# A change to a kernel

A Trainium2 kernel in raw Bass. Each change is traced through the code before it is run; then its result is given, and at the end why.

## The inputs

From the reference program:

~~~python
D_MODEL = 1024
BATCH = 1
SEQ = 512
DEPTH = 2
CHUNK = 64
N_A_LAYERS = DEPTH // 2
N_B_LAYERS = DEPTH - N_A_LAYERS
SSM_EXPAND = 2
D_INNER = SSM_EXPAND * D_MODEL
SSM_HEAD_DIM = 64
SSM_HEADS = D_INNER // SSM_HEAD_DIM
SSM_GROUPS = 8
SSM_HEADS_PER_GROUP = SSM_HEADS // SSM_GROUPS
D_STATE = 128
D_CONV = 4
CONV_DIM = D_INNER + 2 * SSM_GROUPS * D_STATE
D_IN_PROJ = 2 * D_INNER + 2 * SSM_GROUPS * D_STATE + SSM_HEADS
DT_MIN = 1e-3
DT_MAX = 1e-1
SB_HEADS = 16
SB_HEAD_DIM = D_MODEL // SB_HEADS
SB_WIDTH = SB_HEADS * SB_HEAD_DIM
Q_BLOCK = 128
D_FF = 4 * D_MODEL
DEEPNORM_ALPHA = (2 * DEPTH) ** 0.25
DEEPNORM_BETA = (8 * DEPTH) ** -0.25
LN_EPS = 1e-5
RMS_EPS = 1e-5
DEPTH_2 = 1
HEAD_DIM = 64
RWKV_HEADS = 8
RWKV_WIDTH = RWKV_HEADS * HEAD_DIM
ATT_HEADS = 8
ATT_WIDTH = ATT_HEADS * HEAD_DIM
IDX_HEADS = 8
IDX_DIM = 64
DECAY_RANK = 64
AAA_RANK = 64
GATE_RANK = 128
MAX_TOPK = 256
ROPE_THETA = 10000.0
D_FF_2 = ((8 * D_MODEL // 3 + 255) // 256) * 256
def setup_inputs(seed=0):
    out = dict(first_inputs(seed))
    for name, value in second_inputs(seed + 1).items():
        if name != "x":
            out[name + "_2"] = value
    return out
def setup_inputs(seed=0):
    import zlib
    import numpy as np
    out = dict(_drawn_inputs(seed))
    spreads = {}
    factors = {'ssm_conv_b': 2.854, 'k_k_2': 46.237, 'k_a_2': 2.833, 'lnx_g_2': 3.516, 'lnx_b_2': 24.234}
    for name, (base, spread) in spreads.items():
        noise = np.random.default_rng([zlib.crc32(name.encode()), seed]).standard_normal(out[name].shape)
        drawn = base * np.exp(spread * noise) if base else spread * noise
        out[name] = __import__('jax').numpy.asarray(drawn.astype(out[name].dtype))
    for name, factor in factors.items():
        out[name] = (out[name] * factor).astype(out[name].dtype)
    return out
~~~

## The kernel

This version passes the check below. Parts that the changes do not touch are left out, as marked.

~~~python
import itertools
import math
from contextlib import ExitStack
from dataclasses import dataclass
import numpy as np
import concourse.bass as bass
from concourse import mybir
F32 = mybir.dt.float32
F32R = mybir.dt.float32r
ALU = mybir.AluOpType
ACT = mybir.ActivationFunctionType
AX_X = mybir.AxisListType.X
P = 128
SEQ = 512
# ... lines 15 to 30 left out
SSM_HEADS = D_INNER // 64
SSM_GROUPS = 8
HPG = SSM_HEADS // SSM_GROUPS
# ... lines 34 to 43 left out
IDXW = 512 + 64 + 8
D_FF2 = 2816
TOPK = 128
NHEAD = 8
NHP = NHEAD // 2
DECAY_UNIT = math.exp(-0.5)
# ... lines 50 to 55 stand in the diff
    half = HD // 2
    inv = (np.float32(1.0) / (np.float32(10000.0) ** (np.arange(half, dtype=np.float32) * np.float32(2.0) / np.float32(HD)))).astype(np.float32)
    ang = (np.arange(SEQ, dtype=np.float32)[:, None] * inv[None, :]).astype(np.float32)
    return np.concatenate([np.cos(ang), np.sin(ang)], axis=1).astype(np.float32)
class Split:
    def __init__(self, high, low):
        self.high, self.low = high, low
class Gemm:
    def __init__(self, kit, w, k_tiles, c0, cols, feature, k_from=0, banks=BANKS, apart=1, shift=0,
                 by_tile=False):
        self.kit, self.feature, self.banks, self.apart = kit, feature, banks, apart
# ... lines 67 to 83 left out
    def bank(self, n):
        return (self.tile0 - self.phase0 + n + self.shift) % self.banks * self.apart
    def tensor(self, pe, x, after=None, norm=None):
        kit = self.kit
        i, tile = self.chunk0, self.tile0
        for j, (n, blocks) in enumerate(self.parts):
# ... lines 90 to 97 left out
            for _ in self.part(pe, x, i, tile, n, blocks):
# ... lines 99 to 103 left out
    def part(self, pe, x, i, tile, n, blocks):
        kit = self.kit
        tiles, rows = -(-n // P) if self.feature else NT, min(P, n) if self.feature else P
        order = [(b, m) for m in range(tiles) for b in range(len(blocks))] if self.by_tile else \
            [(b, m) for b in range(len(blocks)) for m in range(tiles)]
        for b, m in order:
            k0, nk = blocks[b]
            w = kit.split_ring[(i + b) % SPLIT]
            t = tile + m
            if m == 0:
                pe.wait_ge(kit.chunk_split, i + b + 1)
            if b == 0 and t - self.phase0 >= self.banks:
                pe.wait_ge(kit.tile_free, t - self.banks + 1)
            out = kit.psum[0:rows, self.bank(t - self.tile0), 0:WIDE if self.feature else n]
            for k in range(nk):
                xk = x(k0 + k)
                pairs = ((w.high, xk.high), (w.low, xk.high), (w.high, xk.low))
                for q, (wp, xp) in enumerate(pairs):
                    first = b == 0 and k == 0 and q == 0
                    last = b == len(blocks) - 1 and k == nk - 1 and q == 2
                    if self.feature:
                        mm = pe.matmul(out, wp[:, k, m * P:m * P + rows], xp, start=first, stop=last)
                    else:
                        mm = pe.matmul(out, xp[:, m * P:(m + 1) * P], wp[:, k, 0:n], start=first, stop=last)
            if b == len(blocks) - 1:
                mm.then_inc(kit.tile_ready, 1)
            elif m == tiles - 1:
                mm.then_inc(kit.part_used, 1)
            yield
# ... lines 133 to 139 left out
        kit = self.kit
# ... lines 141 to 167 left out
    def halves(self, pe, x, n, blocks, norm):
        kit = self.kit
        half = SEQ // 2
        for s in range(2):
            norm.wait_read(pe, 2 * s + 1)
            cols = slice(s * half, (s + 1) * half)
            for b, (k0, nk) in enumerate(blocks):
# ... lines 175 to 178 left out
                for m in range(n // P):
# ... lines 180 to 183 left out
                    for k in range(nk):
                        xk = x(k0 + k)
                        for q, (wp, xp) in enumerate(((w.high, xk.high), (w.low, xk.high), (w.high, xk.low))):
                            first = b == 0 and k == 0 and q == 0
                            last = b == len(blocks) - 1 and k == nk - 1 and q == 2
                            mm = pe.matmul(out, wp[:, k, m * P:(m + 1) * P], xp[:, cols], start=first, stop=last,
                                           skip_group_check=True)
# ... lines 191 to 204 left out
class Project:
    def __init__(self, kit, w, k_tiles, k_from=0, by_column=None):
        self.kit, self.by_column = kit, by_column
# ... lines 208 to 228 left out
    def bank(self, i):
        return (self.tile0 - self.phase0 + i) % BANKS
    def products(self, pe, x, i, k0, nk, t, n, first, last):
        kit = self.kit
# ... lines 233 to 244 left out
    def tensor(self, pe, x, before=None, norm=None):
        kit = self.kit
# ... lines 247 to 298 left out
class Chain:
    def __init__(self, eng, sem):
        self.eng, self.sem, self.n = eng, sem, 0
    def __call__(self, ins):
        self.n += 1
        ins.then_inc(self.sem, 1)
        self.eng.wait_ge(self.sem, self.n)
    def mark(self, ins):
        self.n += 1
        ins.then_inc(self.sem, 1)
# ... lines 309 to 311 left out
class Kit:
# ... lines 313 to 315 left out
        self.psum = self.tensor_psum("psum", [P, BANKS, WIDE])
# ... lines 317 to 336 left out
    def split_chunks(self, pool, upto):
        for i in range(self.split_done, min(upto, len(self.chunks))):
            _, _, nk, _, n = self.chunks[i]
# ... lines 340 to 343 left out
            pool.tensor_scalar(part.high[:, 0:nk, 0:n], raw, 1.0, 0.0, ALU.mult, ALU.add).then_inc(self.high_made, 1)
            pool.wait_ge(self.high_made, i + 1)
            for k in range(nk):
                low = pool.tensor_tensor(part.low[:, k, 0:n], raw[:, k, :], part.high[:, k, 0:n].bitcast(F32), ALU.subtract)
            low.then_inc(self.chunk_split, 1)
# ... lines 349 to 355 left out
    def sem(self, name):
        return self.ctx.enter_context(self.nc.semaphore(name))
def over(ap, n):
    return ap.unsqueeze(len(ap.shape)).broadcast_to(list(ap.shape) + [n])
def across(ap, n):
    return ap.unsqueeze(1).broadcast_to([ap.shape[0], n, ap.shape[1]])
# ... lines 362 to 369 left out
class Norm:
    def __init__(self, kit, m, gemm, alpha, mode, eps, gain=None, final=None):
        self.kit, self.m, self.gemm, self.alpha, self.mode, self.gain = kit, m, gemm, alpha, mode, gain
# ... lines 373 to 386 left out
    def turn(self, pe, t):
        pe.wait_ge(self.s_norm, self.tok0 + t + 1)
        for j in range(2):
            bank = self.gemm.bank(2 * t + j)
# ... lines 391 to 398 left out
    def low_parts(self, dve, t):
        m = self.m
        for j in range(2):
            dve.wait_ge(self.s_high, self.turn0 + 2 * t + j + 1)
            ps = self.turned(t, j)
            high, low = (x[:, 4 * j:4 * j + 4, t * P:(t + 1) * P] for x in (m.xin.high, m.xin.low))
            if not self.rms:
                dve.tensor_tensor(low, ps, high.bitcast(F32), ALU.subtract).then_inc(self.s_tf, 1)
            else:
                for q in range(4):
                    ins = dve.scalar_tensor_tensor(out=low[:, q], in0=ps[:, q], scalar=m.col(self.gain, 4 * j + q),
                                                   in1=high[:, q].bitcast(F32), op0=ALU.mult, op1=ALU.subtract)
                ins.then_inc(self.s_tf, 1)
# ... lines 412 to 437 left out
    def vector(self, dve):
        m = self.m
        step = self.kit.vector_chain(dve)
        for t in range(NT):
# ... lines 442 to 445 left out
            if self.mode in ("ln", "ln+rms"):
# ... lines 447 to 449 left out
                ins = dve.scalar_tensor_tensor(out=ht, in0=ht, scalar=r, in1=m.rows[:, 1, :], op0=ALU.mult, op1=ALU.add)
                if self.both:
# ... lines 452 to 457 left out
                    ins = dve.tensor_scalar(m.unit[:, t, :], ht, r, None, ALU.mult)
            elif self.mode == "rms":
                r = self.inverse(dve, step, t, 0)
                ins = dve.tensor_scalar(m.unit[:, t, :], ht, r, None, ALU.mult)
            else:
                r = self.inverse(dve, step, t, 0)
                ins = dve.scalar_tensor_tensor(out=ht, in0=ht, scalar=r, in1=m.rows[:, 0, :], op0=ALU.mult, op1=ALU.mult)
            ins.then_inc(self.s_norm, 1)
# ... lines 466 to 469 left out
    def scalar(self, act):
# ... lines 471 to 482 left out
        def high(t):
            if self.final is not None:
                return
            for j in range(2):
# ... lines 487 to 489 left out
                if not self.rms:
                    ins = act.activation(dst, ps, ACT.Copy)
                else:
                    for q in range(4):
                        ins = act.activation(dst[:, q], ps[:, q], ACT.Copy, scale=m.col(self.gain, 4 * j + q))
                ins.then_inc(self.s_high, 1)
# ... lines 496 to 502 left out
    def rows(self, act, gain, bias=None):
        act.dma_start(self.m.rows[:, 0, :], gain.partition_broadcast(P)).then_inc(self.s_rows, 16)
        if bias is not None:
            act.dma_start(self.m.rows[:, 1, :], bias.partition_broadcast(P)).then_inc(self.s_rows, 16)
def project_norm(nc, kit, m, w, k_tiles, x, alpha, tag, gain=None, mode="ln", eps="ln", late=False):
# ... lines 508 to 521 left out
    kit.norm = norm
    return tensor, vector, scalar, gpsimd
def cut_pair_masks(kit, m, pool):
    cut = Chain(pool, m.pair_masks_cut)
# ... lines 526 to 529 left out
        part = m.pair_mask[:, n, :].rearrange("p (q h r) -> p q h r", h=2, r=b)[:, :, half, :]
        lo = 0 if n == 0 else b
        cut(pool.memset(part, 1.0))
        cut(pool.affine_select(out=part, in_=part, compare_op=ALU.is_ge, fill=0.0, base=-lo,
                               pattern=[[-2 * b, P // (2 * b)], [0, b]], channel_multiplier=1))
        cut(pool.affine_select(out=part, in_=part, compare_op=ALU.is_ge, fill=0.0, base=lo + b - 1,
                               pattern=[[2 * b, P // (2 * b)], [0, b]], channel_multiplier=-1))
# ... lines 537 to 539 left out
def mlp(nc, kit, m, w1, w2, tag, mode="ln", eps="ln", gain=None):
# ... lines 541 to 543 left out
    before = kit.norm
# ... lines 545 to 556 left out
    def scalar(act):
        norm.rows(act, *m.ln_rows[tag])
        for n in range(2 * HALF):
# ... lines 560 to 564 left out
            act.activation(m.relu_tmp[:, n % 2, :], ps, ACT.Relu).then_inc(kit.tile_free, 1)
# ... lines 566 to 568 left out
            act.activation(m.hid.high[:, n % HALF, :], m.relu_tmp[:, n % 2, :], ACT.Square).then_inc(s_high, 1)
        norm.scalar(act)
    def vector(dve):
        step = kit.vector_chain(dve)
        for q in range(2):
            for n in range(q * HALF, (q + 1) * HALF):
# ... lines 575 to 579 left out
                dve.tensor_tensor(m.hid.low[:, n % HALF, :], sq, m.hid.high[:, n % HALF, :].bitcast(F32), ALU.subtract)\
# ... lines 581 to 586 left out
    kit.norm = norm
    return tensor, vector, scalar, gpsimd
def load_parameters(m, a, sp):
    at = 0
    for name, n in ROWS:
        sp.dma_start(m.par_rows[at:at + n, 0, :], a[name].rearrange("(r c) -> r c", c=P)).then_inc(m.parameter_rows_landed, 16)
        at += n
# ... lines 594 to 607 stand in the diff
@dataclass
class Inlet:
    gemm: object
    first: int
    conv: object
# ... lines 613 to 616 left out
def mamba_in(nc, kit, m, a):
# ... lines 618 to 622 left out
    kit.phase_tile0 = kit.tiles
# ... lines 624 to 640 left out
    PARAMETERS, TURNED_DT, SUMS = 2 * NT + 1, 2 * NT + 2, 2 * NT + 3
    LANDED = 16 * (len(ROWS) + 4)
    nrow = sum(n for _, n in ROWS)
# ... lines 644 to 647 left out
    def conv(dve, n):
# ... lines 649 to 655 left out
        step(dve.tensor_scalar(acc, ps, w[3], m.col("conv_b", n), ALU.mult, ALU.add))
# ... lines 657 to 659 left out
        dve.scalar_tensor_tensor(out=acc[:, 3:], in0=ps[:, :SEQ - 3], scalar=w[0], in1=acc[:, 3:],
                                 op0=ALU.mult, op1=ALU.add).then_inc(kit.tile_free, 1)
# ... lines 662 to 674 left out
    def tensor(pe):
# ... lines 676 to 679 left out
        def turn_x(n):
            t, feats, _ = x_block(n)
# ... lines 682 to 700 left out
        def decay_sums():
            pe.wait_ge(s_dt, DA)
            pe.wait_ge(m.constants_cut, CONSTANT_STEPS)
# ... lines 704 to 737 left out
    def vector(dve):
# ... lines 739 to 748 left out
        def time_steps():
            dve.wait_ge(s_xt, TURNED_DT)
            dve.tensor_tensor(m.dt_raw[:, :, :], kit.psum[:, 7, 0:P].rearrange("p (c h) -> p c h", c=NT),
                              across(m.head_rows[:, 0, :], NT), ALU.add).then_inc(s_dt, 1)
# ... lines 753 to 756 left out
            step(dve.scalar_tensor_tensor(out=m.dt[:, :, :], in0=m.dt_raw[:, :, :], scalar=0.0, in1=m.dt_abs[:, :, :],
                                          op0=ALU.max, op1=ALU.add))
            twice = m.da_twice.rearrange("p c (q h) -> p c q h", q=2)
            step.mark(dve.scalar_tensor_tensor(out=twice[:, :, 0, :], in0=m.dt[:, :, :], scalar=-1.0,
                                               in1=across(m.head_rows[:, 1, :], NT), op0=ALU.mult, op1=ALU.mult))
            step(dve.scalar_tensor_tensor(out=twice[:, :, 1, :], in0=m.dt[:, :, :], scalar=-1.0,
                                          in1=across(m.head_rows[:, 1, :], NT), op0=ALU.mult, op1=ALU.mult))
            dve.engine_nop().then_inc(s_dt, 1)
            dve.wait_ge(s_exp, SUMS_READ)
            w = m.wend[:, :, :].rearrange("p a b -> p (a b)")
# ... lines 767 to 769 left out
            low = m.sums_r[SSM_HEADS:2 * SSM_HEADS, :]
            dve.tensor_tensor(low, kit.psum[SSM_HEADS:2 * SSM_HEADS, 6, :], low.bitcast(F32), ALU.subtract)\
# ... lines 772 to 775 left out
            dve.tensor_tensor(m.wend[:, :, :], m.wend[:, :, :], m.dt[:, :, :], ALU.mult)
        dve.wait_ge(s_sel, 1)
        ident = m.ident[0:2 * SSM_HEADS, 0:2 * SSM_HEADS]
        dve.tensor_reduce(m.head_of_group, ident.rearrange("p (q r) -> p r q", r=HPG), AX_X, ALU.add)
        step(dve.tensor_reduce(m.group_twice, ident.rearrange("p (q r) -> p q r", r=HPG), AX_X, ALU.add))
        dve.tensor_tensor(m.group_r, m.group_twice[:, 0:SSM_GROUPS], m.group_twice[:, SSM_GROUPS:2 * SSM_GROUPS], ALU.add)
# ... lines 782 to 792 left out
    def scalar(act):
        def turned(n):
# ... lines 795 to 797 left out
            act.activation(dst, kit.psum[:, BK + n % 2, :].rearrange("p (c d) -> p c d", c=NT), ACT.Copy).then_inc(s_tf, 1)
        def time_steps():
            act.wait_ge(s_par, LANDED)
            act.activation(m.head_rows[:, 1, :], m.head_rows[:, 1, :], ACT.Exp).then_inc(s_exp, 1)
            g0.wait_free(act, NT - 1)
            act.activation(m.dt_rows, gd.wait_tile(act, 0)[0:SSM_HEADS, :], ACT.Copy).then_inc(kit.tile_free, 1)
            act.wait_ge(s_dt, ABS)
            act.activation(m.dt_abs[:, :, :], m.dt_abs[:, :, :], ACT.Exp, scale=-1.0).then_inc(s_exp, 1)
            act.wait_ge(s_exp, 2)
            act.activation(m.dt_abs[:, :, :], m.dt_abs[:, :, :], ACT.Ln, bias=m.one).then_inc(s_exp, 1)
            act.wait_ge(s_xt, SUMS)
            cs, end = kit.psum[:, 7, 0:P], kit.psum[:, 7, P:2 * P]
            act.activation(m.ncs[:, :, :].rearrange("p a b -> p (a b)"), cs, ACT.Copy, scale=-1.0)
            act.activation(m.ecs[:, :, :].rearrange("p a b -> p (a b)"), cs, ACT.Exp)
            act.activation(m.eend[:, :, :].rearrange("p a b -> p (a b)"), end, ACT.Exp).then_inc(s_exp, 1)
            act.activation(m.sums_r, kit.psum[0:2 * SSM_HEADS, 6, :], ACT.Copy).then_inc(s_exp, 1)
            act.wait_ge(s_dt, TO_END)
            act.activation(m.wend[:, :, :], m.wend[:, :, :], ACT.Exp).then_inc(s_exp, 1)
        for n in range(2 * NT):
            _, feats, cols = x_block(n)
            act.wait_ge(s_xt, n + 1)
            act.activation(m.xin.high[:, feats, cols], kit.psum[:, n % 4, :].rearrange("p (q c) -> p q c", q=4),
                           ACT.Copy).then_inc(s_xh, 1)
        act.wait_ge(s_xt, PARAMETERS)
        act.activation(m.par_cols[:, 0, 0:nrow], kit.psum[:, 7, 0:nrow], ACT.Copy)
        act.activation(m.par_cols[:, 1, :], kit.psum[:, 7, P:2 * P], ACT.Copy).then_inc(s_xh, 1)
# ... lines 824 to 831 left out
    def gpsimd(pool):
        base = Chain(pool, s_base)
        fills = [(m.ident, 0.0), (m.ones, 1.0), (m.upper, 1.0), (m.upper_strict, 1.0),
# ... lines 835 to 840 left out
        cut = Chain(pool, s_sel)
        cut.mark(pool.affine_select(out=m.ident[:, :], in_=m.ident[:, :], compare_op=ALU.not_equal, fill=1.0, base=0,
                                    pattern=[[-1, P]], channel_multiplier=1))
        cut.wait()
# ... lines 845 to 848 left out
class StateSpaceCore:
    PART = 2 * NT
    STEPS = NT * SSM_GROUPS
    GW = HPG * 64
    SUMS, DECAYS, OUTPUTS, TURNS = 1, 3, 5, 7
# ... lines 854 to 856 left out
    def __init__(self, nc, kit, m, a):
        self.kit, self.m, self.a = kit, m, a
        self.inlet = m.inlet
        self.g = Gemm(kit, a["w_in"], KD, 0, D_INNER, False, banks=NT, apart=2, shift=2)
        self.pieces = [2 + (i in self.LONGER) for i in range(self.STEPS)]
        assert self.AHEAD + sum(self.pieces) == 5 * 4 * NT
        self.over = []
        for j in range(SSM_GROUPS // 2):
            at = [i for i in range(self.STEPS) if self.AHEAD + sum(self.pieces[:i + 1]) >= 4 * NT * (j + 2)]
            self.over.append(at[0])
        self.s_dec = kit.sem("decay_exponents_ready")
        self.s_e = kit.sem("decay_matrix_ready")
        self.s_cb = kit.sem("cb_ready")
        self.s_mix = kit.sem("mix_matrix_ready")
        self.s_xw = kit.sem("weighted_x_ready")
        self.s_skip = kit.sem("skip_term_ready")
        self.s_y = kit.sem("chunk_products_ready")
        self.s_new = kit.sem("chunk_state_added")
        self.s_fold = kit.sem("chunk_output_added")
# ... lines 876 to 891 left out
    def heads(self, g):
        return slice(g * HPG, (g + 1) * HPG)
# ... lines 894 to 896 left out
        kit, m = self.kit, self.m
# ... lines 898 to 903 left out
    def start(self, pe, t, n):
        if n == 0:
            self.g.wait_free(pe, self.g.count - NT + t)
        elif t == 0:
            pe.wait_ge(self.s_e, self.STEPS)
            pe.wait_ge(self.s_fold, self.STEPS)
# ... lines 910 to 917 left out
    def between(self, pe, n, b, t):
        left = [k for i in range(self.STEPS, self.STEPS + 2 * NT) for k in self.turns(i)]
# ... lines 920 to 923 left out
    def tensor(self, pe):
        kit, m = self.kit, self.m
# ... lines 926 to 928 left out
        def go_on(n):
            nonlocal done
            for _ in range(n):
# ... lines 932 to 934 left out
                done += 1
        def decays(i):
            c, g = self.split(i)
            if i == 0:
                pe.wait_ge(kit.tile_free, last.gemm.tile0)
# ... lines 940 to 950 stand in the diff
            if c == 0:
                pe.wait_ge(last.s_silu, X_TILES + SSM_GROUPS + g + 1)
            if i >= 1:
                pe.wait_ge(self.s_mix, i)
                pe.wait_ge(self.s_new, self.states(i))
            pe.matmul(kit.psum[:, self.SUMS, 0:P], m.bcF[:, g, blk], m.bcF[:, SSM_GROUPS + g, blk],
                      start=True, stop=True).then_inc(self.s_cb, 1)
        def outputs(i):
# ... lines 959 to 967 left out
            pe.wait_ge(self.s_mix, i + 1)
            if c < NT - 1:
                pe.matmul(kit.psum[:, self.SUMS, P:P + self.GW], m.bTok[:, c, g * P:(g + 1) * P], m.xw[:, i % 2, :],
                          start=True, stop=True)
            for r in range(HPG):
                mm = pe.matmul(yb[:, r * 64:(r + 1) * 64], m.decay[:, r, :], m.xdt[:, i % 2, r * 64:(r + 1) * 64],
                               start=True, stop=True)
            mm.then_inc(self.s_y, 1)
        go_on(self.AHEAD)
        for i in range(self.STEPS):
            decays(i)
            go_on(1)
            products(i)
            for k in self.turns(i):
                self.turn(pe, k)
            go_on(self.pieces[i] - 1)
            outputs(i)
    def scalar(self, act):
        kit, m = self.kit, self.m
        def exp(i):
            c, g = self.split(i)
            act.wait_ge(self.s_dec, i + 1)
            for r in range(HPG):
                h = g * HPG + r
                ins = act.activation(m.decay[:, r, :], kit.psum[:, self.DECAYS, r * P:(r + 1) * P], ACT.Exp,
                                     bias=m.ncs[:, c, h:h + 1])
            ins.then_inc(self.s_e, 1)
        def silu(n):
            ps = self.g.wait_tile(act, n)
            if n >= NT:
                act.wait_ge(self.s_gated, n - NT + 1)
            act.activation(self.gate(n % NT), ps, ACT.Silu).then_inc(kit.tile_free, 1)
        def squares(j, t):
            act.wait_ge(self.s_gated, NT * j + t + 1)
            if t == 0 and j >= 1:
# ... lines 1003 to 1009 left out
        def inverse(j):
            r = m.gstd[:, :, 2 * j:2 * j + 2]
            act.wait_ge(self.s_ss, 2 * NT * (j + 1))
            act.activation(r, m.gss[:, :, 2 * j:2 * j + 2], ACT.Ln, bias=m.eps["rms"], scale=1.0 / self.GW).then_inc(self.s_rms, 1)
            act.wait_ge(self.s_rms, 2 * j + 1)
            act.activation(r, r, ACT.Exp, scale=-0.5).then_inc(self.s_rms, 1)
        def normalise(j):
            act.wait_ge(self.s_rms, 2 * j + 2)
            for t in range(NT):
                for g in (2 * j, 2 * j + 1):
                    act.activation(self.x(t, g), self.x(t, g), ACT.Copy, scale=m.gstd[:, t, g:g + 1]).then_inc(self.s_norm, 1)
        def high(k):
            act.wait_ge(self.s_tr, k + 1)
            act.activation(m.y_tile(k).high, kit.psum[:, self.TURNS, :], ACT.Copy, scale=m.col("norm_w", k))\
               .then_inc(self.s_yh, 1)
        for i in range(self.STEPS + 9):
            if i < self.STEPS:
                exp(i)
            if i == self.STEPS:
                act.wait_ge(self.s_y, self.STEPS)
# ... lines 1030 to 1046 left out
    def gpsimd(self, pool):
        kit, m = self.kit, self.m
        def weigh(i):
            c, g = self.split(i)
            x = self.by_head(self.x(c, g))
            if i >= 2:
                pool.wait_ge(self.s_y, i - 1)
            ins = pool.tensor_tensor(self.by_head(m.xdt[:, i % 2, :]), x, over(m.dt[:, c, self.heads(g)], 64), ALU.mult)
            if c < NT - 1:
                ins = pool.tensor_tensor(self.by_head(m.xw[:, i % 2, :]), x, over(m.wend[:, c, self.heads(g)], 64), ALU.mult)
            ins.then_inc(self.s_xw, 1)
# ... lines 1058 to 1064 left out
        for i in range(self.STEPS):
            weigh(i)
            skip(i)
            if i >= NT:
                kit.split_chunks(pool, self.g.chunk0 + 3 + (4 * (i - NT) + 2) // 7)
        kit.split_chunks(pool, self.g.last_chunk + SPLIT)
    def vector(self, dve):
# ... lines 1072 to 1081 stand in the diff
            yb, new = kit.psum[:, self.OUTPUTS, :], kit.psum[:, self.SUMS, P:P + self.GW]
            dve.wait_ge(self.s_y, i + 1)
            if c == 0:
                dve.tensor_copy(s, new).then_inc(self.s_new, 1)
            elif c < NT - 1:
                dve.wait_ge(self.s_new, self.states(i - 1))
                st(dve.tensor_tensor(self.by_head(s), self.by_head(s), over(m.eend[:, c, self.heads(g)], 64), ALU.mult))
                dve.tensor_tensor(s, s, new, ALU.add).then_inc(self.s_new, 1)
            dve.wait_ge(self.s_skip, i + 1)
            if c == 0:
                dve.tensor_tensor(y, y, yb[:, 0:self.GW], ALU.add).then_inc(self.s_fold, 1)
            else:
                st.mark(dve.tensor_tensor(y, y, yb[:, 0:self.GW], ALU.add))
                st(dve.tensor_tensor(self.by_head(m.ytmp), self.by_head(yb[:, self.GW:2 * self.GW]),
                                     over(m.ecs[:, c, self.heads(g)], 64), ALU.mult))
                dve.tensor_tensor(y, y, m.ytmp, ALU.add).then_inc(self.s_fold, 1)
# ... lines 1098 to 1102 left out
        def low(k):
            dve.wait_ge(self.s_yh, k + 1)
            dve.scalar_tensor_tensor(out=m.y_tile(k).low, in0=kit.psum[:, self.TURNS, :], scalar=m.col("norm_w", k),
# ... lines 1106 to 1108 left out
        for i in range(self.STEPS + 9):
            if 1 <= i <= self.STEPS:
                fold(i - 1)
            if i < self.STEPS:
# ... lines 1113 to 1119 left out
            for k in self.turns(i):
                low(k)
# ... lines 1122 to 1128 left out
    before = kit.norm
# ... lines 1130 to 1146 left out
def sb_attend(nc, kit, m, a):
# ... lines 1148 to 1160 left out
    SPANS = [(2, 896, 384, (2, 3)), (1, 512, 384, (1,)), (0, 0, 512, (0,))]
    NS = len(SPANS)
    def bank(h, b, q=None):
# ... lines 1164 to 1169 left out
    def own_queries(buf, h, n):
        _, c, w, blocks = SPANS[n]
# ... lines 1172 to 1231 left out
    def scalar(act):
# ... lines 1233 to 1238 left out
        def ln(h):
            for n, (bk, c, w, _) in enumerate(SPANS):
# ... lines 1241 to 1243 left out
                ins = act.activation(m.sp[:, h % 2, c:c + w], kit.psum[:, 3 * (h % 2) + bk, 0:w], ACT.Abs)
            ins.then_inc(s_soft, 1)
            act.wait_ge(s_soft, 3 * h + 1)
            t = m.sp[:, h % 2, :]
            act.activation(t, t, ACT.Exp, scale=-1.0).then_inc(s_soft, 1)
            act.wait_ge(s_soft, 3 * h + 2)
            act.activation(t, t, ACT.Ln, bias=m.one).then_inc(s_soft, 1)
# ... lines 1251 to 1253 left out
        for h in range(SB_HEADS + 2):
# ... lines 1255 to 1258 left out
            if h >= 3 and h % 2 == 1:
                p = (h - 3) // 2
                act.wait_ge(s_o, p + 1)
                act.activation(m.xin.high[:, p, :], kit.psum[:, 6 + p % 2, :], ACT.Copy).then_inc(s_oh, 1)
# ... lines 1263 to 1269 left out
    def vector(dve):
# ... lines 1271 to 1280 left out
        def cut(h, n, newer):
            dve.wait_ge(kit.vector_step, step.n - newer)
            own = own_queries(m.sp, h, n)
            dve.tensor_tensor(own, own, across(m.upper_strict[:, :], own.shape[1]), ALU.mult).then_inc(s_lo, 1)
        def low(p):
# ... lines 1286 to 1293 left out
    def gpsimd(pool):
        def sums(h):
# ... lines 1296 to 1304 left out
            pool.tensor_tensor(later(h, 0, 2 * P), packed(m.sp, h, 1, 2 * P), later(h, 1), ALU.add).then_inc(s_t, 1)
        sums(0)
        for h in range(SB_HEADS):
            if h + 1 < SB_HEADS:
                sums(h + 1)
            for n in range(NS):
                pool.wait_ge(s_w, NS * h + n + 1)
                for b in SPANS[n][3]:
                    w = weights(h, b)[:, 0:P]
                    ins = pool.affine_select(out=w, in_=w, compare_op=ALU.is_gt, fill=0.0, base=0, pattern=[[1, P]],
                                             channel_multiplier=-1)
            ins.then_inc(s_cut, 1)
# ... lines 1317 to 1330 left out
def second_front(nc, kit, m, a):
# ... lines 1332 to 1339 left out
    before = kit.norm
    WIDE_ROWS = [12, 13, 4, 5, 6, 7, 0, 1, 2, 3, 8, 9, 10, 11]
    STEPS = NT * NHEAD
# ... lines 1343 to 1387 left out
    def bias(t):
# ... lines 1389 to 1398 left out
    def tensor(pe):
# ... lines 1400 to 1410 left out
        def turn_index(t):
            pe.wait_ge(s_rot, t + 1)
            for j in range(2):
# ... lines 1414 to 1416 left out
                bank = 4 + n % 4
# ... lines 1418 to 1435 left out
        def turn_qk(t):
            if t == 0:
                pe.wait_ge(s_relu, STEPS)
# ... lines 1439 to 1448 left out
        def logits(p):
# ... lines 1450 to 1459 left out
            for s in range(2):
                pe.matmul(kit.psum[:, 4 + s, 0:n], m.ident_r[:, :], bias(t), start=False, stop=True).then_inc(s_lg, 1)
# ... lines 1462 to 1480 left out
        for _ in gj.stream(pe, m.x_tile):
# ... lines 1482 to 1526 left out
    def scalar(act):
        act.dma_start(m.rope[:, :, :], a["rope"].rearrange("(t p) c -> p t c", p=P)).then_inc(s_cs, 16)
        def take(g, n):
# ... lines 1530 to 1533 left out
            act.activation(dst, ps[:, 0:w], ACT.Copy).then_inc(kit.tile_free, 1)
        def copy_index(t):
            act.wait_ge(s_tr, 2 * t + 2)
            ps = kit.psum[:, 4 + (2 * t) % 4, :]
            act.activation(m.idxF[:, :, block(t)], ps.rearrange("p (q c) -> p q c", q=4), ACT.Copy).then_inc(s_tf, 1)
# ... lines 1539 to 1541 left out
            act.activation(m.kidx[64:P, block(t)], ps[64:P, P:2 * P], ACT.Copy).then_inc(s_tf, 1)
        def relu(i):
# ... lines 1544 to 1547 left out
            act.activation(m.relu[:, i % 2, 0:n], kit.psum[:, 4 + i % 4, 0:n], ACT.Relu).then_inc(s_relu, 1)
        def copy_qk(t):
            for j in range(2):
# ... lines 1551 to 1553 left out
                if j == 0:
                    act.activation(m.attq[:, :, block(t)], ps, ACT.Copy, scale=HD ** -0.5).then_inc(s_qf, 1)
                else:
                    act.activation(m.attk[:, :, block(t)], ps, ACT.Copy).then_inc(s_qf, 1)
        def own_part(n):
# ... lines 1559 to 1561 left out
            act.activation(m.rwF[:, f, :], ps, ACT.Copy, scale=m.rest_mu[:, f:f + 1]).then_inc(s_sh, 1)
# ... lines 1563 to 1569 left out
        def copy(i):
# ... lines 1571 to 1574 left out
            else:
                act.wait_ge(s_acc, STEPS)
            act.activation(m.probT[:, i % 2, 0:n], kit.psum[:, 6, 0:n], ACT.Copy).then_inc(s_tc, 1)
        def normalise(p):
            n = pair(p)[2]
            act.wait_ge(s_inv, p + 1)
            for s in range(2):
                x = m.prob[:, (2 * p + s) % 4, 0:n]
                act.activation(x, x, ACT.Copy, scale=m.prec[:, s, :]).then_inc(s_sc, 1)
        def sparse_out(p):
            t, hp, n = pair(p)
            act.wait_ge(s_o, p + 1)
            act.activation(m.ybF[:, hp, block(t)], kit.psum[:, 7, 0:P], ACT.Copy).then_inc(s_yc, 1)
        for n in range(gi.count):
            take(gi, n)
        act.activation(m.kidx[0:NARROW, :], gj.wait_tile(act, 0)[0:NARROW, :], ACT.Copy).then_inc(kit.tile_free, 1)
        act.wait_ge(s_tr, 1)
        act.activation(m.idxTok[:, :, ATT:IDXW], kit.psum[:, 5, 0:NT * NARROW].rearrange("p (t c) -> p t c", t=NT),
                       ACT.Copy).then_inc(s_tf, 1)
# ... lines 1594 to 1638 left out
        for t in range(NHP):
            act.wait_ge(s_ds, t + 1)
            e, cs, prev = m.eF[t], m.cs[t], m.sg[:, t, :]
# ... lines 1642 to 1662 left out
    def vector(dve):
# ... lines 1664 to 1754 left out
        for t in range(NHP):
# ... lines 1756 to 1759 left out
            cs, sg = m.cs[t], m.sg[:, t, :]
# ... lines 1761 to 1781 left out
def rwkv_scan(nc, kit, m, a):
# ... lines 1783 to 1803 left out
    s_y = kit.sem("recurrent_out_ready")
# ... lines 1805 to 1851 left out
    def tensor(pe):
# ... lines 1853 to 1975 left out
        def outputs(c):
            d = c % 2
            for q in range(NHP):
                for g in range(2):
                    pe.matmul(quad(7)[rows(g), q], m.SA[:, head(2 * q + g)], m.br[d][:, g, q, :], start=True, stop=False,
                              skip_group_check=True)
# ... lines 1982 to 2042 left out
    def scalar(act):
        def copies(c):
            d = c % 2
            if c >= 2:
                act.wait_ge(s_y, c - 1)
            for n, dst in enumerate((m.kapC, m.betC, m.gamC, m.vC)):
                act.wait_ge(s_tt, 4 * c + n + 1)
                act.activation(dst[d][:, :], kit.psum[:, 4 + n, :], ACT.Copy).then_inc(s_tr, 1)
        def far(c):
            act.wait_ge(s_ne, 2 * c + 2)
            for g in range(2):
                ins = act.activation(groups(m.farL[c % 2][rows(1)])[:, g], far_half(g), ACT.Copy)
            ins.then_inc(s_fc, 1)
        def level_u(c, lv):
            s = c % 2
            act.wait_ge(s_u[s], product(c, lv))
            act.activation(groups(m.U[s]), level_part(c, 0), ACT.Copy).then_inc(s_uc[s], 1)
        def level_y(c, lv):
            s = c % 2
            act.wait_ge(s_yt[s], version(c, lv))
            act.activation(groups(m.Yc[s]), level_part(c, 256), ACT.Copy).then_inc(s_yu[s], 1)
        def diagonal(c):
# ... lines 2065 to 2069 left out
            for h in range(2):
                ins = act.activation(full[rows(h), :, rows(h)], m.Xc[s][rows(h)], ACT.Copy)
            ins.then_inc(s_xf, 1)
        def mixes(c):
            act.wait_ge(s_z, 3 * c + 1)
            act.activation(m.D[:, :], kit.psum[:, 7, :], ACT.Copy).then_inc(s_sa, 1)
            act.wait_ge(s_z, 3 * c + 2)
            act.activation(m.WT, quad(4), ACT.Copy).then_inc(s_sa, 1)
        def corrections(c):
            act.wait_ge(s_z, 3 * c + 3)
            sa = m.SA[:, :].rearrange("p (q g d) -> p q g d", g=2, d=64)
            for g in range(2):
                ins = act.activation(sa[:, :, g, :], kit.psum[:, 5 + g, 0:NHP * 64].rearrange("p (q d) -> p q d", d=64),
                                     ACT.Copy, scale=-1.0)
            ins.then_inc(s_sa, 1)
        def outputs(c):
            act.wait_ge(s_y, c + 1)
            act.activation(m.yaF[:, :, block(c)], quad(7), ACT.Copy).then_inc(s_yc, 1)
# ... lines 2088 to 2124 left out
    def gpsimd(pool):
# ... lines 2126 to 2133 left out
        cut = Chain(pool, s_z0)
# ... lines 2135 to 2148 left out
    def vector(dve):
# ... lines 2150 to 2163 left out
        def pairs(c, n):
            d = c % 2
            dve.wait_ge(s_pr, 3 * c + n + 1)
            if c >= 2 and n == 0:
                dve.wait_ge(s_y, c - 1)
            dst = (m.gk, m.br, m.gr)[n][d]
            cut = m.upper_strict if n == 0 else m.upper
            for g in range(2):
                dve.tensor_tensor(dst[:, g], quad(PAIR_BANKS[n][g]), across(cut[:, :], NHP), ALU.mult).then_inc(s_pm, 1)
# ... lines 2173 to 2183 left out
        def new_state(c):
# ... lines 2185 to 2187 left out
            if c > 0:
                ins = dve.tensor_tensor(s, old, new, ALU.add)
            else:
                ins = dve.tensor_copy(s, new)
            ins.then_inc(s_st, 1)
# ... lines 2193 to 2218 left out
def finish_merge(nc, kit, m, a):
# ... lines 2220 to 2246 left out
    SUMS, BONUS, SQUARES, GATE, SPREAD = (NHP * n for n in range(5))
    def bank(n):
        return kit.psum[:, 5 + n % 3, :]
    def tensor(pe):
# ... lines 2251 to 2254 left out
        def sums(t):
            if t >= 3:
                pe.wait_ge(s_cen, t - 2)
            pe.matmul(bank(t), m.halves[:, :], m.yaF[:, t, :], start=True, stop=True).then_inc(s_fp, 1)
# ... lines 2259 to 2263 left out
        for t in range(NHP):
# ... lines 2265 to 2269 left out
            pe.matmul(bank(4 + t), m.halves[:, :], m.bonus[:, t, :], start=True, stop=True).then_inc(s_fp, 1)
# ... lines 2271 to 2276 left out
        for t in range(NHP):
# ... lines 2278 to 2281 left out
            pe.matmul(bank(8 + t), m.g_up[:, t * P:(t + 1) * P], m.rwF[:, 13, :], start=True, stop=True).then_inc(s_fp, 1)
# ... lines 2283 to 2303 left out
    def scalar(act):
# ... lines 2305 to 2317 left out
        for t in range(NHP):
            act.wait_ge(s_fp, GATE + t + 1)
            act.activation(m.outgateF[:, t, :], bank(8 + t), ACT.Copy).then_inc(s_gr, 1)
            gate(0, t)
        for t in range(NHP):
            act.wait_ge(s_bv, t + 1)
            act.activation(m.bonus[:, t, :], m.bonus[:, t, :], ACT.Identity, bias=m.col("lnx_b", t)).then_inc(s_bb, 1)
        for t in range(NHP):
            act.activation(m.ybR.high[:, t, :], m.ybF[:, t, :], ACT.Copy).then_inc(s_ybh, 1)
        for t in range(NHP):
            act.wait_ge(s_done, t + 1)
            act.activation(m.yaR.high[:, t, :], m.yaF[:, t, :], ACT.Copy).then_inc(s_yah, 1)
        for n in range(4, 8):
            gate(0, n)
        for j in range(PARTS):
# ... lines 2333 to 2335 left out
            for n in range(4):
                act.wait_ge(s_sum, 4 * j + n + 1)
                act.activation(m.mergedR.high[:, 4 * j + n, :], m.gate_a[:, n, :], ACT.Copy).then_inc(s_high, 1)
    def vector(dve):
# ... lines 2340 to 2344 left out
        for t in range(NHP):
            dve.wait_ge(s_fp, SUMS + t + 1)
            y = m.yaF[:, t, :]
            dve.scalar_tensor_tensor(out=y, in0=bank(t), scalar=-1.0 / HD, in1=y, op0=ALU.mult, op1=ALU.add).then_inc(s_cen, 1)
            dve.scalar_tensor_tensor(out=m.bonus[:, t, :], in0=m.rwF[:, t, :], scalar=m.col("r_k", t),
                                     in1=m.rwF[:, 4 + t, :], op0=ALU.mult, op1=ALU.mult).then_inc(s_bo, 1)
        for t in range(NHP):
            dve.wait_ge(s_fp, BONUS + t + 1)
            dve.tensor_tensor(m.bonus[:, t, :], m.rwF[:, 8 + t, :], bank(4 + t), ALU.mult).then_inc(s_bv, 1)
# ... lines 2354 to 2359 left out
        for t in range(NHP):
            y = m.yaF[:, t, :]
            dve.wait_ge(s_fp, SPREAD + t + 1)
            dve.tensor_tensor(y, y, bank(12 + t), ALU.mult).then_inc(s_nr, 1)
# ... lines 2364 to 2370 left out
            dve.tensor_tensor(m.yaR.low[:, t, :], y, m.yaR.high[:, t, :].bitcast(F32), ALU.subtract).then_inc(s_yal, 1)
# ... lines 2372 to 2374 left out
        for j, (ga, gb, ya, yb) in enumerate(plan):
# ... lines 2376 to 2381 left out
            for n in range(4):
                dve.tensor_tensor(m.gate_a[:, n, :], m.gate_a[:, n, :], m.gate_b[:, n, :], ALU.add).then_inc(s_sum, 1)
# ... lines 2384 to 2390 left out
def ffn(nc, kit, m, a, final):
# ... lines 2392 to 2401 left out
    before = kit.norm
# ... lines 2403 to 2433 left out
    def vector(dve):
        n = 0
        for q, sub in enumerate(plan):
            for gg, gu in sub:
# ... lines 2438 to 2444 left out
                for i in range(gu.count):
                    dve.wait_ge(s_high, n + i + 1)
                    k = n + i - HALF[q]
                    dve.tensor_tensor(m.hid.low[:, k, :], m.gate_a[:, (n + i) % 4, :],
                                      m.hid.high[:, k, :].bitcast(F32), ALU.subtract).then_inc(s_hid, 1)
# ... lines 2450 to 2456 left out
HID = 16
BIG = 20768
class Memory:
    def __init__(self, kit):
# ... lines 2461 to 2464 left out
        self.ident, self.ones, self.upper, self.upper_strict, self.halves, self.neg_ones, self.neg_lower = \
            (consts[:, n] for n in range(7))
        self.ident_r = kit.tensor_sb("exact_identity", [P, P], F32R)[:, :]
        masks_at = kit.nc.sbuf_base
        self.pair_mask = self.own(kit, "pair_masks", 8, P)
        early = kit.nc.alloc_sbuf_tensor_at("decay_sums_by_head", [P, 2, HPG, P], F32R, offset=masks_at)
        self.head_of_group = kit.tensor_sb("head_of_group", [P, HPG])[0:2 * SSM_HEADS, :]
# ... lines 2472 to 2494 left out
        hid = kit.nc.alloc_sbuf_tensor_at("hidden_split", [P, 2, HID, SEQ], F32R, offset=big_at)
        self.hid = Split(hid[:, 0], hid[:, 1])
        self.col0, at = {}, 0
        for name, n in ROWS:
            self.col0[name] = at
            at += n
        self.rest_mu = self.par_cols[:, 0, at:at + RW_COLS // P]
        self.spare = kit.nc.alloc_sbuf_tensor_at("recurrent_second_set", [P, SPARE], F32,
                                                 offset=kit.split_at)
        b, r, s = self.big, self.rows_mem, self.small
        self.par_rows = self.part(b, 0, 2, P)
        self.da_twice = self.part(r, 0, NT, 2 * SSM_HEADS)
        self.dt_raw, self.dt_abs, self.dt, _, self.ncs, self.ecs, self.eend, self.wend = \
            (self.part(s, n * P, NT, SSM_HEADS) for n in range(8))
        self.ytmp = self.part(s, 0, HPG * 64)
        self.bcF = self.part(b, 0, 2 * SSM_GROUPS, SEQ)
        self.dt_rows = self.part(b, 14 * SEQ, SEQ)[0:SSM_HEADS, :]
        pairs = 2 * SSM_HEADS
# ... lines 2513 to 2519 stand in the diff
        self.xw = self.part(b, 9216, 2, HPG * 64)
        self.xT_tok = self.part(b, BIG - 8192, NT, D_INNER)
        self.y = self.xT_tok
        self.bTok = self.h
        self.state = self.part(r, 0, 2, HPG * 64)
# ... lines 2525 to 2553 left out
        self.bias_r = self.hid.low[:, 0:3, :].rearrange("p a b -> p (a b)")
# ... lines 2555 to 2563 left out
        self.cs = [self.part(mem, at, SEQ) for mem, at in ((s, 0), (s, 512), (b, 19456), (b, 19968))]
# ... lines 2565 to 2596 left out
    def part(self, mem, at, *dims):
        ap = mem[:, at:at + int(np.prod(dims))]
        names = "abcd"[:len(dims)]
        if len(dims) == 1:
            return ap
        return ap.rearrange(f"p ({' '.join(names)}) -> p {' '.join(names)}", **dict(zip(names, dims)))
    def col(self, name, k):
        return self.par_cols[:, 0, self.col0[name] + k:self.col0[name] + k + 1]
def build(nc, a, out):
    with ExitStack() as ctx:
        kit = Kit(nc, ctx)
# ... lines 2608 to 2653 left out
        def _(sp):
# ... lines 2655 to 2670 left out
        def _(pe):
            run(pe, 0)
        @block.vector
        def _(dve):
            run(dve, 1)
        @block.scalar
        def _(act):
            run(act, 2)
        @block.gpsimd
        def _(pool):
# ... lines 2681 to 2713 left out
~~~

## The check

Each version is built for the chip and then run in the instruction-level simulator with its race detector on. The run must end, and the outputs must be finite and agree with the reference within bounds. A version can fail by a data race, a semaphore race, a deadlock, NaN or inf, wrong values, a read of memory that it has not written, or a refusal by the build. The simulator fills memory that was never written with NaN and refuses most reads of bytes that still belong to an earlier tile. The race detector takes semaphore waits and drains, with what follows from them, as order. Queue order serves between TensorE's matmuls and transposes, except in the row-tile case below; on another engine it does not order a compute instruction's write after an earlier compute instruction's read, whatever the distance. It also counts as data races, when nothing orders them, two engines on one PSUM bank and 32-partition quadrant, reads included; two matmuls from different row tiles of one tiling mode into one bank and quadrant; and two Pool instructions in which different Q7 cores both read or both write the same 16 partitions, the cores being counted from each operand's start partition. A wait on an engine's compute instruction covers its earlier compute instructions. Most reads of SBUF or PSUM bytes last written under another tensor's name are refused, padding included.

## Change 1, to the kernel above

~~~diff
--- before.py
+++ after.py
@@ -50,6 +50,7 @@
 REMOVED = -3.0e38
 FUTURE = -1.0e38
 FAR = -1.0e30
+LARGEST = 3.0e38
 ROWS = [("mu", RW_COLS // P), ("w0", 4), ("a0", 4), ("k_k", 4), ("k_a", 4), ("r_k", 4), ("lnx_g", 4), ("lnx_b", 4),
         ("conv_b", XBC_TILES), ("norm_w", X_TILES), ("norm1_g", KD), ("norm2_g", KD)]
 def host_rope():
@@ -594,14 +595,13 @@
     sp.dma_start(m.par_rows[:, 1, :], a["conv_w"].rearrange("j (r c) -> (j r) c", c=P)).then_inc(m.parameter_rows_landed, 16)
     for n, ap in enumerate((a["dt_bias"], a["a_log"], a["ssm_d"])):
         sp.dma_start(m.head_rows[:, n, :], ap.partition_broadcast(P)).then_inc(m.parameter_rows_landed, 16)
-CONSTANT_STEPS = 7
+CONSTANT_STEPS = 6
 def more_constants(kit, m, pool):
     cut = Chain(pool, m.constants_cut)
     for t, sign, b in ((m.upper, 1, 0), (m.upper_strict, 1, -1), (m.neg_lower, -1, 0)):
         cut.mark(pool.affine_select(out=t[:, :], in_=t[:, :], compare_op=ALU.is_ge, fill=0.0, base=b,
                                     pattern=[[sign, P]], channel_multiplier=-sign))
     cut(pool.tensor_scalar(m.ident_r, m.ident, 1.0, 0.0, ALU.mult, ALU.add))
-    cut(pool.tensor_scalar(m.past_r, m.upper, -FAR, FAR, ALU.mult, ALU.add))
     cut(pool.memset(m.halves[0:64, 0:64], 1.0))
     cut(pool.memset(m.halves[64:P, 64:P], 1.0))
     assert cut.n == CONSTANT_STEPS
@@ -940,11 +940,9 @@
             if i >= 1:
                 pe.wait_ge(self.s_e, i)
             bank = kit.psum[:, self.DECAYS, :]
-            pe.matmul(bank.rearrange("p (h l) -> p h l", h=HPG), m.ident_r[:, :], across(m.past_r[:, :], HPG),
-                      start=True, stop=True, skip_group_check=True)
             sums = m.sums_by_head[c // 2][:, c % 2].rearrange("p r l -> p (r l)")
             pe.matmul(bank, m.group_r[:, g:g + 1].broadcast_to([2 * SSM_HEADS, P]), sums,
-                      start=False, stop=True, skip_group_check=True).then_inc(self.s_dec, 1)
+                      start=True, stop=True).then_inc(self.s_dec, 1)
         def products(i):
             c, g = self.split(i)
             blk = slice(c * P, (c + 1) * P)
@@ -1072,10 +1070,11 @@
         kit, m = self.kit, self.m
         st = kit.vector_chain(dve)
         def mix(i):
+            dve.wait_ge(self.s_cb, i + 1)
+            st(dve.tensor_tensor(m.past_cb, kit.psum[:, self.SUMS, 0:P], m.upper, ALU.mult))
             dve.wait_ge(self.s_e, i + 1)
-            dve.wait_ge(self.s_cb, i + 1)
-            dve.tensor_tensor(m.decay[:, :, :], m.decay[:, :, :], across(kit.psum[:, self.SUMS, 0:P], HPG), ALU.mult)\
-               .then_inc(self.s_mix, 1)
+            dve.scalar_tensor_tensor(out=m.decay[:, :, :], in0=m.decay[:, :, :], scalar=LARGEST, in1=across(m.past_cb, HPG),
+                                     op0=ALU.min, op1=ALU.mult).then_inc(self.s_mix, 1)
         def fold(i):
             c, g = self.split(i)
             y, s = self.x(c, g), m.state[:, g % 2, :]
@@ -2513,7 +2512,7 @@
         self.sums_r = self.hid.high[0:pairs, 15, :]
         self.sums_by_head = [early[0:pairs], self.hid.low[0:pairs, 6:8, :].rearrange("p a b -> p (a b)")
                              .rearrange("p (c r l) -> p c r l", c=2, r=HPG)]
-        self.past_r = self.hid.low[:, 8, 0:P]
+        self.past_cb = self.part(b, 12288, P)
         self.xring = self.part(b, 8192, 8, SEQ)
         self.decay = self.part(b, 8192, HPG, P)
         self.xdt = self.part(b, 8704, 2, HPG * 64)
~~~

### Trace

1. Hunks in order.
 - Hunk 1 adds the constant `LARGEST = 3.0e38`.
 - Hunk 2 lowers `CONSTANT_STEPS` from 7 to 6 and drops the Pool write of `m.past_r`.
 - Hunk 3 drops the identity matmul that put the mask into bank 3 (`DECAYS`). The sums matmul becomes `start=True` and loses `skip_group_check`.
 - Hunk 4 makes `mix` wait on `s_cb` first, then write `m.past_cb` = bank 1 columns 0:128 times `m.upper` through `st`. It then waits on `s_e` and runs min and multiply on `m.decay`, incrementing `s_mix`.
 - Hunk 5 replaces `past_r` (`hid.low[:, 8, 0:P]`) with `past_cb = self.part(b, 12288, P)`.

2. Does the constant count hold? The loop makes 3 marks (upper, upper_strict, neg_lower), `ident_r` is the fourth, and the two `halves` memsets are the fifth and sixth. `assert cut.n == CONSTANT_STEPS` holds at 6, and `pe.wait_ge(m.constants_cut, CONSTANT_STEPS)` is reachable by name. The chained wait after `ident_r` asks for 4, which the marks and that instruction supply.

3. Is the mask the same mask? `upper` keeps 1 where l - s >= 0, with s the partition and l the column. The cb product is B block transposed times C block, so it also has s on partitions and l on columns. The old `upper * (-FAR) + FAR` gave 0 on the kept part and -1e30 elsewhere. Zeroing cb where s > l removes the same entries, and `across(m.past_cb, HPG)` repeats it over four heads as before.

4. Bank 3. With the identity matmul gone, `start=True` on a [128, 512] output covers the whole bank in all four quadrants, so every element is overwritten and no stale bit matters. The increment of `s_dec` sits on the remaining matmul. The wait `pe.wait_ge(self.s_e, i)` stays above it, so at i = 1 PE overwrites the bank only after ACT's exp(0) has read it. The group opens and closes in one instruction, and the core's other banks are 1, 5, 7 and the Gemm's 0, 2, 4, 6.

5. Space for `past_cb`. In big, `bcF` takes 0..8192, `decay` 8192..8704, `xdt` 8704..9216, `xw` 9216..9728 and `xring` 8192..12288. `sums_by_head[1]` is `hid.low[6:8]`, at 8192 + 3072 = 11264..12288. `xT_tok` starts at 20768 - 8192 = 12576. The new tile is 12288..12416, inside the gap and exactly the old `past_r` bytes. Its writer and its reader both use the big tensor's name, and DVE writes it before the first read.

6. Is `m.upper` complete when DVE first reads it? DVE waits `s_cb >= 1`. PE produced that after `decay_sums`, which waits for all six constant steps, so the order follows through PE.

7. Read after write on DVE: VectorE gives no safe same-engine read-after-write. The `st(...)` around the first `tensor_tensor` increments the chain and waits before the next instruction.

8. Write after read of `past_cb` between trips. Can mix(1) overwrite it while mix(0)'s last instruction still reads? mix(1) waits `s_cb >= 2`; products(1) on PE runs `pe.wait_ge(self.s_mix, i)` with i = 1 before that cb matmul, and mix(0)'s reader increments `s_mix` to 1. A middle trip, i = 16, needs s_mix 16 for s_cb 17. The last, i = 31, needs s_mix 31 for s_cb 32. All are ordered.

9. Bank 1 conflicts. DVE now reads cb earlier, before `s_e`. Where c < NT - 1, the next PE write of bank 1 is outputs(i), after `pe.wait_ge(self.s_mix, i + 1)`, and that increment follows the cb read on DVE behind the chain wait. products(i+1) also waits for s_mix and s_new. No printed ACT line reads bank 1 in the core. The moved read stays inside the old window.

10. Deadlock. PE issues decays(i), then pieces of the Gemm, then products(i). ACT's exp(i) needs only `s_dec`. DVE's first wait is on s_cb i+1, which needs s_mix i and s_new up to the earlier states, all from earlier DVE instructions. The old body already waited for both semaphores before its one instruction, so swapping them adds no cycle. The placement of `mix` in the loop is in left-out lines. The extra `st` count uses the shared chain's live count, as the `st` calls in `fold` do.

11. Buffer `m.decay`. exp(i+1) overwrites it after `s_dec`, whose PE matmul comes after outputs(i), the reader. This order never rested on the removed matmul.

12. Operand legality. The first instruction has one PSUM input. The second has only SBUF tensors, all starting at partition 0, and an fp32 immediate of 3.0e38, below fp32's maximum. The shapes are [128,4,128] against a broadcast [128,4,128].

13. Numbers. Without -1e30, exp now sees cs[l] - cs[s] for s > l, which is positive and grows to the sum of dt times A over 127 steps. With dt near `DT_MAX` 0.1 and a rate of 10, that is about 127, and fp32 exp overflows above about 88. The draw of `a_log` is not printed, but some heads may well give +inf in `m.decay`. Does it spread? `op0=ALU.min` with 3.0e38 turns inf into 3.0e38, and multiplying by an exact zero gives zero. No inf times 0 arises, and the kept half has exponents at or below about 0. NaN would need a non-finite cb, which nothing printed produces.

14. The remaining question is whether a transient inf written by ACT is itself refused. The stated condition is finite outputs, yet inf on the way is a listed fault, and the Trainium skill does not say how the simulator treats it. Nothing printed prevents the inf from being stored.

15. Weighing: ordering, space, counts and mask algebra close. The riskiest new access is the reused `past_cb`, closed by `pe.wait_ge(self.s_mix, i)` in products. The one open risk is the overflow before the clamp, a possible E. The clamp handles its value, so the forecast is that the version passes, with that reservation.

Verdict before the run: it passes the check (chance of passing: 66 in 100).

### Result

The version produced NaN or inf.

~~~text
NonfiniteError: dt.float32@psum_set+1792:[[4096, 128], [1, 128]]_acted has 23 nonfinite elements, 0.140380859375%
~~~

## Trying a fix

Steps 13 and 14 found it. Offset 1792 is 3 * 512 + 256: bank 3 (`DECAYS`), columns 256:384, so r = 2 in `exp`. Its activation gave 23 nonfinite among 16384 values, before `LARGEST` could act. The exponent needs bounding before `ACT.Exp`; `ACT.Abs` preserves its kept half.

~~~diff
--- before.py
+++ after.py
@@ -867,4 +867,5 @@
         self.s_dec = kit.sem("decay_exponents_ready")
         self.s_e = kit.sem("decay_matrix_ready")
+        self.s_gap = kit.sem("decay_distances_ready")
         self.s_cb = kit.sem("cb_ready")
         self.s_mix = kit.sem("mix_matrix_ready")
@@ -988,7 +989,9 @@
             for r in range(HPG):
                 h = g * HPG + r
-                ins = act.activation(m.decay[:, r, :], kit.psum[:, self.DECAYS, r * P:(r + 1) * P], ACT.Exp,
+                ins = act.activation(m.decay[:, r, :], kit.psum[:, self.DECAYS, r * P:(r + 1) * P], ACT.Abs,
                                      bias=m.ncs[:, c, h:h + 1])
-            ins.then_inc(self.s_e, 1)
+            ins.then_inc(self.s_gap, 1)
+            act.wait_ge(self.s_gap, i + 1)
+            act.activation(m.decay[:, :, :], m.decay[:, :, :], ACT.Exp, scale=-1.0).then_inc(self.s_e, 1)
         def silu(n):
             ps = self.g.wait_tile(act, n)
~~~

On the kept half the exponent is nonpositive up to rounding, so `Exp` of minus its magnitude is the same decay; elsewhere it is at most one, and `m.past_cb` zeroes it. `s_gap` orders the in-place `Exp` after all four `Abs` writes, and `s_e` still follows every bank 3 read. One more semaphore is used, whose total is not printed. A later fault that the early stop hid is the other risk. Chance of passing: 86 in 100.

The patched version passed the check.

The pass confirms that bounding the exponent removes the refused value and that `s_gap` suffices as order; the patched version was not run on a chip. This cures the fault: the mask matmul stays out and `m.past_cb` still masks. It costs one more semaphore and a second ScalarE pass over `m.decay`. `ALU.min` with `LARGEST` now has nothing to clamp, since every entry of `m.decay` is at most 1 up to rounding.

## Why change 1 failed

The rule comes from the check's list, where NaN or inf is a fault, and from the message, which names the result of the Exp rather than an output of the kernel: the result of that activation had to be finite, although a later instruction would clamp and mask it. Before the change, the matmul of `m.past_r` added -1e30 where s > l, so Exp gave 0 there.

By the code's arithmetic, a chip would likely get min(inf, 3.0e38) * 0 = 0, so only the checker objects (not run).

The trace in hindsight. Step 13 reached the overflow. Step 15 went wrong in weighing it. Step 14 noted that "inf on the way is a listed fault" and that "Nothing printed prevents the inf from being stored". Step 15 then set this aside with "The clamp handles its value". That assumed that only the final outputs are tested, although the failure list names "NaN or inf" without limiting it to the outputs.

The clamp itself was evidence. `scalar=LARGEST` with `ALU.min` has work to do only if Exp's output exceeds 3.0e38, and it reads `m.decay` only after ACT has stored it. Step 13's rate of 10 is not printed, so its 127 was an estimate of the size, not a count. Steps 3, 4 and 8, on the mask, bank 3 and the reuse of `past_cb`, hold, and the patched version relies on them.

To carry over. When a mask moves from before an exponential to after it, bound the exponent over the entries that the mask used to suppress, where it can overflow there. A later min or a multiply by zero does not remove an inf that this check already refuses at the instruction producing it.
